# A change to a kernel

A Trainium2 kernel in raw Bass for eight cores. Each change is traced through the code before it is run; then its result is given, and at the end why.

## The inputs

From the reference program:

~~~python
D_MODEL = 1024
BATCH = 4
SEQ = 4096
DEPTH = 1
MEM_LEN = 256
EPS = 1e-6
CONV_WIDTH = CONV_HEADS = None
CONV_K = 3
CONV_GROUPS = 8
CONV_DIM = D_MODEL
GM_HEADS = 8
GM_HEAD_DIM = D_MODEL // GM_HEADS
GM_DIM = GM_HEADS * GM_HEAD_DIM
CHUNK = 128
MIX_DIM = CONV_DIM + GM_DIM
IN_DIM = 4 * CONV_DIM + 3 * GM_DIM
X_HEADS = 4
X_HEAD_DIM = D_MODEL // X_HEADS
kernel_name = "hybrid_shortconv_gmlp_memxattn_block"
def setup_inputs(seed: int = 0) -> dict:
    key = jax.random.key(seed)
    ks = jax.random.split(key, 20)
    f32 = jnp.float32
    L = DEPTH
    nrm = lambda k, shape, scale: jax.random.normal(k, shape, f32) * scale
    return {
        "x": nrm(ks[0], (BATCH, SEQ, D_MODEL), 1.0),
        "mem": nrm(ks[1], (BATCH, MEM_LEN, D_MODEL), 1.0),
        "norm_mix_g": 1.0 + nrm(ks[2], (L, D_MODEL), 0.02),
        "w_in": nrm(ks[3], (L, D_MODEL, IN_DIM), D_MODEL ** -0.5),
        "conv_w": nrm(ks[4], (L, CONV_K, CONV_DIM), CONV_K ** -0.5),
        "gm_ln_g": 1.0 + nrm(ks[5], (L, GM_DIM), 0.02),
        "gm_ln_b": nrm(ks[6], (L, GM_DIM), 0.02),
        "gm_ws": nrm(ks[7], (L, GM_HEADS, CHUNK, CHUNK), 0.5 * CHUNK ** -0.5),
        "gm_bs": 1.0 + nrm(ks[8], (L, GM_HEADS, CHUNK), 0.02),
        "w_out": nrm(ks[9], (L, MIX_DIM, D_MODEL), MIX_DIM ** -0.5),
        "norm_x_g": 1.0 + nrm(ks[10], (L, D_MODEL), 0.02),
        "norm_mem_g": 1.0 + nrm(ks[11], (L, D_MODEL), 0.02),
        "w_q": nrm(ks[12], (L, D_MODEL, D_MODEL), D_MODEL ** -0.5),
        "w_kv": nrm(ks[13], (L, D_MODEL, 2 * D_MODEL), D_MODEL ** -0.5),
        "w_xo": nrm(ks[14], (L, D_MODEL, D_MODEL), D_MODEL ** -0.5),
        "norm_final_g": 1.0 + nrm(ks[15], (D_MODEL,), 0.02),
    }
~~~

## The kernel

This version passes the check below. Parts that the changes do not touch are left out, as marked.

~~~python
import numpy as np
from contextlib import ExitStack
import concourse.bass as bass
import concourse.mybir as mybir
from concourse.bass_utils import run_bass_kernel_spmd
F32 = mybir.dt.float32
BF16 = mybir.dt.bfloat16
AF = mybir.ActivationFunctionType
ALU = mybir.AluOpType
EPS = 1e-6
NCORES = 8
TOK = 2048
NT = 16
D = 1024
NSLOT = 7
PF = 3
NXS = 12
NX1 = 4
NS2 = 3
REGB = 35200
W_EL = 8192
class Arena:
    def __init__(self, base_ap, nelem):
        self.base = base_ap
        self.n = nelem
        self.off = 0
    def alloc(self, free_shape, dtype):
        n = int(np.prod(free_shape))
        nb = n * (2 if dtype == F32 else 1)
        nb = (nb + 15) // 16 * 16
        assert self.off + nb <= self.n, ("arena overflow", self.off, nb, self.n)
# ... lines 32 to 43 left out
GROUPS = [(kind, 0, tg) for tg in range(4) for kind in ("gc", "xa", "za", "gb")]
# ... lines 45 to 49 left out
FOLD = [("M", k, hp) for k in range(8) for hp in range(2)] + [("O", c, cg) for c in range(8) for cg in range(2)]
def zb_groups(j):
    return [g for tg in range(4) for g in (("zb", j, tg), FOLD[4 * j + tg])]
def v_groups(i):
    return [("v", i, tt) for tt in range(4)]
def u_groups(i):
    return [("u", 4 * (i // 4) + hh, i % 4) for hh in range(4)]
# ... lines 57 to 62 left out
GNO = {g: n for n, g in enumerate(GROUPS)}
KNO = {}
# ... lines 65 to 67 left out
BLOCKS = [("gc", 0), ("xa", 0), ("za", 0), ("gb", 0)]
# ... lines 69 to 72 left out
BNO = {b: n for n, b in enumerate(BLOCKS)}
COL = {"gb": 0, "gc": 1024, "xa": 2048, "za": 3072, "u": 4096, "zb": 5120}
NORM = [0, 1, 2, 3, 16] + list(range(4, 16)) + [17, 18]
NPOS = {i: n + 1 for n, i in enumerate(NORM)}
ON_ACT = [i for i in NORM if i < 17 and i % 4 in (0, 3)]
ON_DVE = [i for i in NORM if i not in ON_ACT]
def build_program():
    nc = bass.Bass("TRN2", target_bir_lowering=False)
    def din(name, shape):
        return nc.dram_tensor(name, list(shape), F32, kind="ExternalInput").ap()
# ... lines 83 to 102 left out
    out_d = nc.dram_tensor("out", [TOK, D], F32, kind="ExternalOutput").ap()
# ... lines 104 to 108 left out
    with ExitStack() as es:
        def sb(name, shape, dt):
            return es.enter_context(nc.sbuf_tensor("sb_" + name, list(shape), dt))
        def sem(name):
            return es.enter_context(nc.semaphore("s_" + name))
# ... lines 114 to 127 left out
        psf = [es.enter_context(nc.psum_tensor("ps%d" % b, [128, 512], F32)) for b in range(8)]
# ... lines 129 to 132 left out
        wxo = wout[:, 8:16, :]
        wv = [wout[:, 4 * cg:4 * cg + 4, :].rearrange("p j n -> p (j n)").rearrange("p (k n) -> p k n", k=8)
              for cg in range(2)]
        vo = regB[:, 0:W_EL].rearrange("p (k n) -> p k n", k=8)
        ar = Arena(regB, REGB)
# ... lines 138 to 171 left out
        ar = Arena(regA, 16400)
        x1 = ar.alloc([NX1, 1024], F32)
        gfin = ar.alloc([1024], F32)
        x1b = ar.alloc([2, 1024], BF16)
        x1T = ar.alloc([2, 8, 128], BF16)
        sq2 = ar.alloc([1024], BF16)
        ar = Arena(regB, late_end + NSLOT * 1024)
        ar.off = late_end
        Pb = ar.alloc([2, 1024], BF16)
        PT = ar.alloc([2, 8, 128], BF16)
        ssa = ar.alloc([NS2], F32)
        ssb = ar.alloc([NS2], F32)
        tma = ar.alloc([NS2], F32)
        tmb = ar.alloc([NS2], F32)
        rsa = ar.alloc([NS2], F32)
        rsb = ar.alloc([NS2], F32)
        smx = ar.alloc([2, 4], F32)
        nmx = ar.alloc([2, 4], F32)
        den = ar.alloc([2, 4], F32)
        rden = ar.alloc([2, 4], F32)
        def xst(i):
            s = i % NXS if i < 16 else -(i - 15)
            return mixT[:, 4 + s, :].bitcast(F32)
        def tbank(i):
            return psT[4 + i % 4]
        def dst_of(i):
            if i < 16:
                return hT, 2 + i * 128, 0, 128
            if i == 16:
                return hT, 0, 126, 2
            return mT, (i - 17) * 128, 0, 128
        s_ident, s_gmixb, s_gmem, s_gx = sem("ident"), sem("gmixb"), sem("gmem"), sem("gx")
        s_convw, s_lng, s_lnb, s_bsb = sem("convw"), sem("lng"), sem("lnb"), sem("bsb")
        s_wsb, s_tril, s_gfin = sem("wsb"), sem("tril"), sem("gfin")
        s_x = {i: sem("x%d" % i) for i in NORM}
        s_wb = [sem("wb%d" % n) for n in range(NSLOT)]
        s_wkv = [sem("wkv%d" % n) for n in range(4)]
        s_wout = [sem("wout%d" % n) for n in range(4)]
        s_wqt, s_wxo = sem("wqt"), sem("wxo")
        s_wv = [sem("wv%d" % n) for n in range(2)]
        s_x1 = [sem("x1_%d" % n) for n in range(NX1)]
        s_st = [sem("st%d" % n) for n in range(NX1)]
        s_const = sem("const")
        s_sq, s_tms, s_rs, s_hn, s_T = sem("sq"), sem("tms"), sem("rs"), sem("hn"), sem("T")
        s_hTa, s_hTd = sem("hTa"), sem("hTd")
        s_mm = sem("mm")
        s_of = {k: sem("ev_" + k) for k in ("gc", "xa", "za", "gb", "zb", "v", "u", "k", "vt", "M", "O")}
        s_halo, s_gch, s_yh = sem("halo"), sem("gch"), sem("yh")
        s_cv, s_gbc, s_a = sem("cv"), sem("gbc"), sem("a")
        s_wsm, s_wsT, s_wct, s_wsum, s_rb = sem("wsm"), sem("wsT"), sem("wct"), sem("wsum"), sem("rb")
        s_st4, s_mv, s_t4, s_r4, s_p4, s_n4 = sem("st4"), sem("mv"), sem("t4"), sem("r4"), sem("p4"), sem("n4")
        s_ab, s_sp, s_spt, s_bu, s_b = sem("ab"), sem("sp"), sem("spt"), sem("bu"), sem("b")
        s_s1, s_xa1, s_sqa, s_tma, s_rsa = sem("s1"), sem("xa1"), sem("sqa"), sem("tma"), sem("rsa")
        s_xb, s_nT, s_tb, s_sc, s_mx, s_nb = sem("xb"), sem("nT"), sem("tb"), sem("sc"), sem("mx"), sem("nb")
        s_E, s_rd, s_P, s_PT, s_pt, s_xo = sem("E"), sem("rd"), sem("P"), sem("PT"), sem("pt"), sem("xo")
        s_xa2, s_sqb, s_tmb, s_rsb, s_fin = sem("xa2"), sem("sqb"), sem("tmb"), sem("rsb"), sem("fin")
        def back_of(i):
            return (s_hTa, ON_ACT.index(i) + 1) if i in ON_ACT else (s_hTd, ON_DVE.index(i) + 1)
        def n_act(upto):
            return len([i for i in ON_ACT if i in upto])
        def n_dve(upto):
            return len([i for i in ON_DVE if i in upto])
        def ringno(j, tg):
            return 4 * j + tg
        def head(m):
            return 4 * (m // 16) + m % 4, m // 4 % 4
        S1B, SCB, OUTB, XTB, PTB = (6, 7), (0, 1), (2, 3), 4, 5
        SPB = (3, 4, 5)
        def pe_transpose(e, i):
            e.wait_ge(s_hn, NPOS[i])
            before = [t for t in NORM[:NPOS[i] - 1] if t % 4 == i % 4]
            if before:
                gone, val = back_of(before[-1])
                e.wait_ge(gone, val)
            pT = tbank(i)
            for kc in range(8):
                ins = e.transpose(out=pT[:, kc * 128:(kc + 1) * 128], in_=hn[:, i % 4, kc * 128:(kc + 1) * 128],
                                  identity=ident[:])
            ins.then_inc(s_T, 1)
        def pe_bank(e, g):
            n = GNO[g]
            if n >= 3:
                was = GROUPS[n - 3]
                e.wait_ge(s_of[was[0]], KNO[was])
            return psf[n % 3]
        def pe_group(e, kind, j, tg):
            bi = BNO[kind, j]
            slot = bi % NSLOT
            if tg == 0:
                e.wait_ge(s_wb[slot], 16 * (bi // NSLOT + 1))
            ps = pe_bank(e, (kind, j, tg))
            for k in range(8):
                ins = e.matmul(out=ps[:, :], lhsT=wblk[:, slot, k, :], rhs=hT[:, k, 2 + tg * 512:2 + (tg + 1) * 512],
                               start=(k == 0), stop=(k == 7))
            ins.then_inc(s_mm, 1)
        def pe_halo(e, j):
            if j > 0:
                e.wait_ge(s_gch, j)
            for kind, off in (("gc", 0), ("xa", 2)):
                slot = BNO[kind, j] % NSLOT
                for k in range(8):
                    ins = e.matmul(out=psf[3][:, off:off + 2], lhsT=wblk[:, slot, k, :], rhs=hT[:, k, 0:2],
                                   start=(k == 0), stop=(k == 7))
            ins.then_inc(s_halo, 1)
        def pe_kv(e):
            e.wait_ge(s_hTd, len(ON_DVE))
            for n in range(16):
                kind, c = ("k", n) if n < 8 else ("vt", n - 8)
                if n % 4 == 0:
                    e.wait_ge(s_wkv[n // 4], 16)
                ps = pe_bank(e, (kind, c, 0))
                for k in range(8):
                    ins = e.matmul(out=ps[:, 0:256], lhsT=wkv[:, k, n * 128:(n + 1) * 128], rhs=mT[:, k, :],
                                   start=(k == 0), stop=(k == 7))
                ins.then_inc(s_mm, 1)
        def pe_fold(e, g):
            kind, a, b = g
            ps = pe_bank(e, g)
            if kind == "M":
# ... lines 291 to 293 left out
                for hh in range(2):
                    h = 2 * b + hh
                    for kk in range(2):
                        ins = e.matmul(out=ps[:, hh * 256:(hh + 1) * 256], lhsT=wqt[:, 2 * h + kk, a * 128:(a + 1) * 128],
                                       rhs=kT[:, 2 * h + kk, :], start=(kk == 0), stop=(kk == 1))
            else:
                if (a, b) == (0, 0):
                    e.wait_ge(s_wxo, 16)
                    e.wait_ge(s_of["vt"], 8)
                h, mt = divmod(a, 2)
                for kk in range(2):
                    ins = e.matmul(out=ps[:, :], lhsT=vT[:, 2 * h + kk, mt * 128:(mt + 1) * 128],
                                   rhs=wxo[:, 2 * h + kk, b * 512:(b + 1) * 512], start=(kk == 0), stop=(kk == 1))
            ins.then_inc(s_mm, 1)
        def pe_v(e, i):
            cg, tg = divmod(i, 4)
            if tg == 0:
                e.wait_ge(s_wv[cg], 16)
            for tt in range(4):
                ps = pe_bank(e, ("v", i, tt))
                lo = 2 + (4 * tg + tt) * 128
                for k in range(8):
                    ins = e.matmul(out=ps[:, :], lhsT=hT[:, k, lo:lo + 128], rhs=wv[cg][:, k, :],
                                   start=(k == 0), stop=(k == 7))
                ins.then_inc(s_mm, 1)
        def pe_sp(e, m):
            i, hh = divmod(m, 4)
            j, tg = head(m)
            e.wait_ge(s_ab, 16 * i + 12 + hh + 1)
            if m == 0:
                e.wait_ge(s_rb, 8)
            if m >= 3:
                e.wait_ge(s_spt, m - 2)
            for ck in range(4):
                ins = e.matmul(out=psf[SPB[m % 3]][:, ck * 128:(ck + 1) * 128],
                               lhsT=gv[i % 2][:, ck, hh * 128:(hh + 1) * 128], rhs=WcT[:, j, :], start=True, stop=True)
            ins.then_inc(s_sp, 1)
        def pe_s1(e, t, cg):
            if t >= 1:
                e.wait_ge(s_xa1, 2 * (t - 1) + cg + 1)
            if t % 4 == 0 and cg == 0:
                e.wait_ge(s_b, 4 * (4 + t // 4) + 4)
            for n, jc in enumerate((8, 9, 10, 11, 12, 13, 14, 15, 0, 1, 2, 3, 4, 5, 6, 7)):
                if t == 0 and cg == 0 and jc % 4 == 0:
                    e.wait_ge(s_wout[jc // 4], 16)
                ins = e.matmul(out=psf[S1B[cg]][:, :], lhsT=mixT[:, jc, t * 128:(t + 1) * 128],
                               rhs=wout[:, jc, cg * 512:(cg + 1) * 512], start=(n == 0), stop=(n == 15))
            ins.then_inc(s_s1, 1)
        def pe_xT(e, t):
            e.wait_ge(s_xb, t + 1)
            if t == 0:
                e.wait_ge(s_spt, 32)
            else:
                e.wait_ge(s_tb, t)
            for kc in range(8):
                ins = e.transpose(out=psT[4][:, kc * 128:(kc + 1) * 128], in_=x1b[:, t % 2, kc * 128:(kc + 1) * 128],
                                  identity=ident[:])
            ins.then_inc(s_nT, 1)
        def pe_scores(e, t, b):
            if b == 0:
                e.wait_ge(s_tb, t + 1)
            if t == 0:
                e.wait_ge(s_of["u"], 32)
                e.wait_ge(s_of["v"], 32)
            else:
                e.wait_ge(s_E, 4 * (t - 1) + 2 * b + 2)
            for k in range(8):
                ins = e.matmul(out=psf[SCB[b]][:, :], lhsT=x1T[:, t % 2, k, :], rhs=km[:, k, b * 512:(b + 1) * 512],
                               start=(k == 0), stop=(k == 7))
            ins.then_inc(s_sc, 1)
        def pe_PT(e, t):
            e.wait_ge(s_P, 4 * t + 4)
            if t > 0:
                e.wait_ge(s_pt, t)
            for c in range(8):
                ins = e.transpose(out=psT[5][:, c * 128:(c + 1) * 128], in_=Pb[:, t % 2, c * 128:(c + 1) * 128],
                                  identity=ident[:])
            ins.then_inc(s_PT, 1)
        def pe_out(e, t, cg):
            if cg == 0:
                e.wait_ge(s_pt, t + 1)
            if t >= 1:
                e.wait_ge(s_xa2, 2 * (t - 1) + cg + 1)
            for c in range(8):
                ins = e.matmul(out=psf[OUTB[cg]][:, :], lhsT=PT[:, t % 2, c, :], rhs=vo[:, c, cg * 512:(cg + 1) * 512],
                               start=(c == 0), stop=(c == 7))
            ins.then_inc(s_xo, 1)
        def pe_attention(e):
            pe_s1(e, 1, 0)
            pe_xT(e, 0)
            pe_s1(e, 1, 1)
            pe_scores(e, 0, 0)
            pe_scores(e, 0, 1)
            for n in range(2, NT - 1):
                pe_s1(e, n, 0)
                pe_PT(e, n - 2)
                pe_xT(e, n - 1)
                pe_s1(e, n, 1)
                pe_scores(e, n - 1, 0)
                pe_scores(e, n - 1, 1)
                if n < NT - 2:
                    pe_out(e, n - 2, 0)
                    pe_out(e, n - 2, 1)
            pe_s1(e, 15, 0)
            pe_xT(e, 14)
            pe_s1(e, 15, 1)
            pe_scores(e, 14, 0)
            pe_scores(e, 14, 1)
            pe_out(e, 12, 0)
            pe_xT(e, 15)
            pe_PT(e, 13)
            pe_out(e, 12, 1)
            pe_scores(e, 15, 0)
            pe_PT(e, 14)
            pe_scores(e, 15, 1)
            pe_out(e, 13, 0)
            pe_out(e, 13, 1)
            pe_PT(e, 15)
            pe_out(e, 14, 0)
            pe_out(e, 14, 1)
            pe_out(e, 15, 0)
            pe_out(e, 15, 1)
        def pe_prog(e):
            e.wait_ge(s_ident, 16)
            for i in (0, 1, 2, 3, 16):
                pe_transpose(e, i)
            for tg in range(4):
                done = NORM[:NORM.index(4 * tg + 3) + 1]
                e.wait_ge(s_hTa, n_act(done))
                e.wait_ge(s_hTd, n_dve(done))
                pe_group(e, "gc", 0, tg)
                pe_group(e, "xa", 0, tg)
                if tg < 3:
                    pe_transpose(e, 4 * tg + 4)
                    pe_transpose(e, 4 * tg + 5)
                pe_group(e, "za", 0, tg)
                if tg == 0:
                    e.wait_ge(s_hTa, n_act(NORM[:5]))
                    pe_halo(e, 0)
                if tg < 3:
                    pe_transpose(e, 4 * tg + 6)
                    pe_transpose(e, 4 * tg + 7)
                pe_group(e, "gb", 0, tg)
            pe_transpose(e, 17)
            pe_transpose(e, 18)
            for j in range(1, 8):
                if j == 3:
                    pe_kv(e)
                for tg in range(4):
                    pe_group(e, "gc", j, tg)
                    pe_group(e, "xa", j, tg)
                    if tg == 0:
                        pe_halo(e, j)
                if j == 4:
# ... lines 448 to 486 left out
        def act_square(e, i):
            n = NPOS[i]
            e.wait_ge(s_x[i], 16)
            if n >= 3:
                e.wait_ge(s_sq, n - 1)
            e.activation(out=sqj[:, n % 2, :], in_=xst(i), func=AF.Square,
                         accum_out=ss[:, n - 1:n]).then_inc(s_sq, 1)
        def act_back(e, i):
            dst, lo, src, n = dst_of(i)
            e.wait_ge(s_T, NPOS[i])
            pv = tbank(i).rearrange("p (k t) -> p k t", k=8)
            e.activation(out=dst[:, :, lo:lo + n], in_=pv[:, :, src:src + n], func=AF.Copy).then_inc(s_hTa, 1)
        def act_evict(e, g, out, func, width=512):
            n = GNO[g]
            e.wait_ge(s_mm, n + 1)
            e.activation(out=out, in_=psf[n % 3][:, 0:width], func=func).then_inc(s_of[g[0]], 1)
        def act_gc(e, j, tg):
            s = ringno(j, tg)
            if s >= 2:
                e.wait_ge(s_of["xa"], s - 1)
            act_evict(e, ("gc", j, tg), gcs[:, tg % 2, :], AF.Copy)
        def act_halo(e, j):
            e.wait_ge(s_halo, j + 1)
            if j > 0:
                e.wait_ge(s_yh, j)
            e.activation(out=gch[:, 0:4], in_=psf[3][:, 0:4], func=AF.Copy).then_inc(s_gch, 1)
        def act_gb(e, j, tg):
            s = ringno(j, tg)
            if s >= 2:
                e.wait_ge(s_gbc, s - 1)
            act_evict(e, ("gb", j, tg), gbs[:, tg % 2, :], AF.Copy)
        def act_v(e, i, tt):
            if i >= 2 and tt == 0:
                e.wait_ge(s_sp, 4 * (i - 2) + 4)
            act_evict(e, ("v", i, tt), gv[i % 2][:, tt, :], AF.Gelu_apprx_tanh)
        def act_u(e, m):
            if m >= 2:
                e.wait_ge(s_bu, m - 1)
            act_evict(e, ("u",) + head(m), gub[:, m % 2, :], AF.Gelu_apprx_tanh)
        def act_norm(e, i, lo, hi):
            for q in range(lo, hi):
                tt, hh = divmod(q, 4)
                if q == lo or q == 8:
                    e.wait_ge(s_n4, 2 * i + q // 8 + 1)
                piece = gv[i % 2][:, tt, hh * 128:(hh + 1) * 128]
                e.activation(out=piece, in_=piece, func=AF.Identity, scale=rs4[:, i % 2, q:q + 1],
                             bias=nmr[:, i % 2, q:q + 1]).then_inc(s_ab, 1)
        def act_sqa(e, t):
            e.wait_ge(s_xa1, 2 * t + 2)
            if t == 15:
                e.wait_ge(s_sqa, t)
            elif t >= 3:
                e.wait_ge(s_sqb, t - 2)
            elif t > 0:
                e.wait_ge(s_sqa, t)
            e.activation(out=sq2, in_=x1[:, t % NX1, :], func=AF.Square,
                         accum_out=ssa[:, t % NS2:t % NS2 + 1]).then_inc(s_sqa, 1)
        def act_sqb(e, t):
            e.wait_ge(s_xa2, 2 * t + 2)
            e.wait_ge(s_sqa, t + 3 if t < 12 else NT)
            if t > 12:
                e.wait_ge(s_sqb, t)
            e.activation(out=sq2, in_=x1[:, t % NX1, :], func=AF.Square,
                         accum_out=ssb[:, t % NS2:t % NS2 + 1]).then_inc(s_sqb, 1)
        def act_exp(e, t):
            for h in range(4):
                if h % 2 == 0:
                    e.wait_ge(s_nb, 2 * t + h // 2 + 1)
                if t >= 2 and h == 0:
                    e.wait_ge(s_PT, t - 1)
                e.activation(out=Pb[:, t % 2, h * 256:(h + 1) * 256],
                             in_=psf[SCB[h // 2]][:, (h % 2) * 256:(h % 2 + 1) * 256], func=AF.Exp,
                             scale=rsa[:, t % NS2:t % NS2 + 1], bias=nmx[:, t % 2, h:h + 1],
                             accum_out=den[:, t % 2, h:h + 1]).then_inc(s_E, 1)
        def act_PT(e, t):
            e.wait_ge(s_PT, t + 1)
            if t >= 2:
                e.wait_ge(s_xo, 2 * (t - 1))
            e.activation(out=PT[:, t % 2, :, :].rearrange("p c t -> p (c t)"), in_=psT[5][:, :],
                         func=AF.Copy).then_inc(s_pt, 1)
        def act_attention(e):
            for n in range(NT - 1):
                if n >= 3:
                    act_sqb(e, n - 3)
                if n >= 2:
                    act_PT(e, n - 2)
                act_sqa(e, n)
                if n >= 1:
                    act_exp(e, n - 1)
            act_sqa(e, 15)
            act_exp(e, 14)
            act_PT(e, 13)
            act_sqb(e, 12)
            act_PT(e, 14)
            act_exp(e, 15)
            act_PT(e, 15)
            act_sqb(e, 13)
            act_sqb(e, 14)
            act_sqb(e, 15)
        def act_prog(e):
            for i in (1, 3, 5, 7, 9, 11):
                e.dma_start(out=xst(i), in_=x_d[i * 128:(i + 1) * 128, :]).then_inc(s_x[i], 16)
            e.wait_ge(s_const, 1)
            e.activation(out=sqj[:, 1, 0:1], in_=mhalf[:, 0:1], func=AF.Square).then_inc(s_sq, 1)
            e.wait_ge(s_sq, 1)
        def act_main(e):
            for i in (0, 1, 2, 3, 16):
                act_square(e, i)
            act_back(e, 0)
            act_back(e, 3)
            act_back(e, 16)
            for i in range(4, 8):
                act_square(e, i)
            for tg in range(4):
                if tg == 1:
                    for i in range(12, 16):
                        act_square(e, i)
                act_gc(e, 0, tg)
                if tg < 3:
                    act_back(e, 4 * tg + 4)
                act_evict(e, ("za", 0, tg), mixT[:, 0, tg * 512:(tg + 1) * 512], AF.Silu)
                if tg == 0:
                    act_halo(e, 0)
                if tg < 3:
                    act_back(e, 4 * tg + 7)
                act_gb(e, 0, tg)
                if tg == 0:
                    for i in range(8, 12):
                        act_square(e, i)
                if tg == 2:
                    act_square(e, 17)
                    act_square(e, 18)
            e.wait_ge(s_hn, len(NORM))
            e.wait_ge(s_sq, len(NORM) + 1)
            for j in range(1, 8):
# ... lines 622 to 664 left out
        def dve_hn(e, i):
# ... lines 666 to 672 left out
            if i < 17:
                ins = e.scalar_tensor_tensor(out=hn[:, i % 4, :], in0=xst(i), scalar=rs[:, n - 1:n], in1=gmixb,
                                             op0=ALU.mult, op1=ALU.mult)
            else:
                ins = e.tensor_scalar(out=hn[:, i % 4, :], in0=xst(i), scalar1=rs[:, n - 1:n], scalar2=None, op0=ALU.mult)
            ins.then_inc(s_hn, 1)
        def dve_back(e, i):
            dst, lo, src, n = dst_of(i)
            e.wait_ge(s_T, NPOS[i])
            pv = tbank(i).rearrange("p (k t) -> p k t", k=8)
            if i < 17:
                ins = e.tensor_copy(out=dst[:, :, lo:lo + n], in_=pv[:, :, src:src + n])
            else:
                ins = e.tensor_tensor(out=dst[:, :, lo:lo + n], in0=pv[:, :, src:src + n],
                                      in1=gmem[:, :].unsqueeze(2).broadcast_to([128, 8, n]), op=ALU.mult)
            ins.then_inc(s_hTd, 1)
        def dve_y(e, j, tg):
            n = GNO["xa", j, tg]
            s = ringno(j, tg)
            e.wait_ge(s_of["gc"], s + 1)
            e.wait_ge(s_mm, n + 1)
            if j >= 2 and tg == 0:
                e.wait_ge(s_cv, 12 * (j - 1))
            e.tensor_tensor(out=ybuf[:, j % 2, 2 + tg * 512:2 + (tg + 1) * 512], in0=psf[n % 3][:, :],
                            in1=gcs[:, tg % 2, :], op=ALU.mult).then_inc(s_of["xa"], 1)
        def dve_yh(e, j):
            e.wait_ge(s_gch, j + 1)
            e.tensor_tensor(out=ybuf[:, j % 2, 0:2], in0=gch[:, 0:2], in1=gch[:, 2:4], op=ALU.mult).then_inc(s_yh, 1)
# ... lines 701 to 722 left out
        def dve_fold(e, g):
# ... lines 724 to 727 left out
            if g == ("O", 0, 0):
                e.wait_ge(s_a, 32)
            e.wait_ge(s_mm, n + 1)
            if kind == "M":
                ins = e.tensor_scalar(out=km[:, a, b * 512:(b + 1) * 512], in0=psf[n % 3][:, :], scalar1=gx[:, a:a + 1],
                                      scalar2=None, op0=ALU.mult)
            else:
                ins = e.tensor_copy(out=vo[:, a, b * 512:(b + 1) * 512], in_=psf[n % 3][:, :])
            ins.then_inc(s_of[kind], 1)
        def dve_sp(e, m):
            j, tg = head(m)
            mix = mixT[:, 8 + j, tg * 512:(tg + 1) * 512]
            e.wait_ge(s_sp, m + 1)
            if m >= 2:
                e.wait_ge(s_b, m - 1)
            e.scalar_tensor_tensor(out=spt[:, m % 2, :].rearrange("p (c t) -> p c t", c=4),
                                   in0=psf[SPB[m % 3]][:, :].rearrange("p (c t) -> p c t", c=4), scalar=lng[:, j:j + 1],
                                   in1=Rb[:, j, :].unsqueeze(1).broadcast_to([128, 4, 128]),
                                   op0=ALU.mult, op1=ALU.add).then_inc(s_spt, 1)
            e.wait_ge(s_spt, m + 1)
            e.wait_ge(s_bu, m + 1)
            e.tensor_tensor(out=mix, in0=mix, in1=spt[:, m % 2, :], op=ALU.mult).then_inc(s_b, 1)
        def dve_stats(e, i, tt):
            par = i % 2
            e.wait_ge(s_of["v"], 4 * i + tt + 1)
            if i >= 2 and tt == 0:
                e.wait_ge(s_mv, 16 * (i - 1))
                e.wait_ge(s_n4, 2 * (i - 1))
            for hh in range(4):
                e.bn_stats(out=stt[:, par, 4 * tt + hh, :],
                           in_=gv[par][:, tt, hh * 128:(hh + 1) * 128]).then_inc(s_st4, 1)
            e.wait_ge(s_st4, 16 * i + 4 * tt + 4)
            for hh in range(4):
                e.bn_aggr(out=mvv[:, par, 4 * tt + hh, :], in_=stt[:, par, 4 * tt + hh, :]).then_inc(s_mv, 1)
        def dve_add1(e, t, cg):
            if cg == 0:
                e.wait_ge(s_x1[t % NX1], 16 * (t // NX1 + 1))
            e.wait_ge(s_s1, 2 * t + cg + 1)
            e.tensor_tensor(out=x1[:, t % NX1, cg * 512:(cg + 1) * 512], in0=psf[S1B[cg]][:, :],
                            in1=x1[:, t % NX1, cg * 512:(cg + 1) * 512], op=ALU.add).then_inc(s_xa1, 1)
        def dve_cast(e, t):
            e.wait_ge(s_xa1, 2 * t + 2)
            if t >= 2:
                e.wait_ge(s_nT, t - 1)
            e.tensor_copy(out=x1b[:, t % 2, :], in_=x1[:, t % NX1, :]).then_inc(s_xb, 1)
        def dve_xT(e, t):
            e.wait_ge(s_nT, t + 1)
            if t >= 2:
                e.wait_ge(s_sc, 2 * (t - 1))
            e.tensor_copy(out=x1T[:, t % 2, :, :].rearrange("p k t -> p (k t)"), in_=psT[4][:, :]).then_inc(s_tb, 1)
        def dve_max(e, t, b):
            e.wait_ge(s_sc, 2 * t + b + 1)
            e.tensor_reduce(out=smx[:, t % 2, 2 * b:2 * b + 2],
                            in_=psf[SCB[b]][:, :].rearrange("p (h m) -> p h m", h=2), op=ALU.max,
                            axis=mybir.AxisListType.X).then_inc(s_mx, 1)
            e.wait_ge(s_mx, 2 * t + b + 1)
            if b == 0:
                e.wait_ge(s_rsa, t + 1)
            e.tensor_scalar(out=nmx[:, t % 2, 2 * b:2 * b + 2], in0=smx[:, t % 2, 2 * b:2 * b + 2],
                            scalar1=rsa[:, t % NS2:t % NS2 + 1], scalar2=-1.0, op0=ALU.mult,
                            op1=ALU.mult).then_inc(s_nb, 1)
        def dve_share(e, t):
            for b in range(2):
                e.wait_ge(s_E, 4 * t + 2 * b + 2)
                e.reciprocal(out=rden[:, t % 2, 2 * b:2 * b + 2], in_=den[:, t % 2, 2 * b:2 * b + 2]).then_inc(s_rd, 1)
                e.wait_ge(s_rd, 2 * t + b + 1)
                for h in (2 * b, 2 * b + 1):
                    e.tensor_scalar(out=Pb[:, t % 2, h * 256:(h + 1) * 256], in0=Pb[:, t % 2, h * 256:(h + 1) * 256],
                                    scalar1=rden[:, t % 2, h:h + 1], scalar2=None, op0=ALU.mult).then_inc(s_P, 1)
        def dve_add2(e, t, cg):
            e.wait_ge(s_xo, 2 * t + cg + 1)
            e.tensor_tensor(out=x1[:, t % NX1, cg * 512:(cg + 1) * 512], in0=psf[OUTB[cg]][:, :],
                            in1=x1[:, t % NX1, cg * 512:(cg + 1) * 512], op=ALU.add).then_inc(s_xa2, 1)
        def dve_fin(e, t):
            if t == 0:
                e.wait_ge(s_gfin, 16)
            e.wait_ge(s_rsb, t + 1)
            e.scalar_tensor_tensor(out=x1[:, t % NX1, :], in0=x1[:, t % NX1, :], scalar=rsb[:, t % NS2:t % NS2 + 1],
                                   in1=gfin, op0=ALU.mult, op1=ALU.mult).then_inc(s_fin, 1)
        def dve_attention(e):
            for n in range(NT - 1):
                dve_add1(e, n, 0)
                if n >= 1:
                    dve_xT(e, n - 1)
                if n >= 3:
                    dve_fin(e, n - 3)
                dve_add1(e, n, 1)
                dve_cast(e, n)
                if n >= 1:
                    dve_max(e, n - 1, 0)
                    dve_max(e, n - 1, 1)
                if 2 <= n < NT - 2:
                    dve_add2(e, n - 2, 0)
                    dve_add2(e, n - 2, 1)
                if n >= 1:
                    dve_share(e, n - 1)
            dve_add1(e, 15, 0)
            dve_xT(e, 14)
            dve_add1(e, 15, 1)
            dve_cast(e, 15)
            dve_max(e, 14, 0)
            dve_max(e, 14, 1)
            dve_add2(e, 12, 0)
            dve_xT(e, 15)
            dve_share(e, 14)
            dve_add2(e, 12, 1)
            dve_max(e, 15, 0)
            dve_max(e, 15, 1)
            dve_share(e, 15)
            dve_add2(e, 13, 0)
            dve_add2(e, 13, 1)
            dve_fin(e, 12)
            dve_add2(e, 14, 0)
            dve_add2(e, 14, 1)
            dve_fin(e, 13)
            dve_add2(e, 15, 0)
            dve_add2(e, 15, 1)
            dve_fin(e, 14)
            dve_fin(e, 15)
        def dve_prog(e):
            for i in (0, 1, 2, 3):
                dve_hn(e, i)
            dve_back(e, 1)
            dve_back(e, 2)
            dve_hn(e, 16)
            for i in range(4, 8):
                dve_hn(e, i)
            for tg in range(4):
                dve_y(e, 0, tg)
                if tg == 0:
                    dve_yh(e, 0)
                if tg < 3:
                    dve_back(e, 4 * tg + 5)
                    dve_back(e, 4 * tg + 6)
                if tg == 1:
                    for i in range(12, 16):
                        dve_hn(e, i)
                dve_conv(e, 0, tg)
                if tg == 0:
                    for i in range(8, 12):
                        dve_hn(e, i)
# ... lines 869 to 911 left out
        def pool_rs(e, i):
            n = NPOS[i]
            e.wait_ge(s_sq, n + 1)
            e.tensor_scalar(out=tms[:, n - 1:n], in0=ss[:, n - 1:n], scalar1=1.0 / D, scalar2=EPS, op0=ALU.mult,
                            op1=ALU.add).then_inc(s_tms, 1)
            e.wait_ge(s_tms, n)
            e.tensor_tensor(out=rs[:, n - 1:n], in0=tms[:, n - 1:n], in1=mhalf[:, 0:1], op=ALU.pow).then_inc(s_rs, 1)
        def pool_blocks(e, lo, hi):
            for bi in range(lo, min(hi, len(BLOCKS))):
                slot = bi % NSLOT
                if bi >= NSLOT:
                    kind, j = BLOCKS[bi - NSLOT]
                    last = GNO[kind, j, 3] + 1
                    if kind == "xa" and j == 0:
                        e.wait_ge(s_halo, 1)
                    e.wait_ge(s_mm, last)
# ... lines 928 to 931 left out
        def pool_mix(e, j, tg):
            s = ringno(j, tg)
            mix = mixT[:, j, tg * 512:(tg + 1) * 512]
            e.wait_ge(s_gbc, s + 1)
            e.wait_ge(s_of["za"], s + 1)
            e.tensor_tensor(out=mix, in0=mix, in1=gbc[:, tg % 2, :], op=ALU.mult).then_inc(s_a, 1)
# ... lines 938 to 954 left out
        def pool_u(e, m):
            j, tg = head(m)
            mix = mixT[:, 8 + j, tg * 512:(tg + 1) * 512]
            e.wait_ge(s_of["u"], m + 1)
            e.tensor_tensor(out=mix, in0=mix, in1=gub[:, m % 2, :], op=ALU.mult).then_inc(s_bu, 1)
        def pool_wout(e, g):
            e.dma_start(out=wout[:, 4 * g:4 * g + 4, :], in_=w_out_v[:, 4 * g:4 * g + 4, :]).then_inc(s_wout[g], 16)
        def pool_rsa(e, t):
            sl = t % NS2
            e.wait_ge(s_sqa, t + 1)
            if t >= 3:
                e.wait_ge(s_E, 4 * (t - 2))
            e.tensor_scalar(out=tma[:, sl:sl + 1], in0=ssa[:, sl:sl + 1], scalar1=256.0 / D, scalar2=256.0 * EPS,
                            op0=ALU.mult, op1=ALU.add).then_inc(s_tma, 1)
            e.wait_ge(s_tma, t + 1)
            e.tensor_tensor(out=rsa[:, sl:sl + 1], in0=tma[:, sl:sl + 1], in1=mhalf[:, 0:1],
                            op=ALU.pow).then_inc(s_rsa, 1)
        def pool_rsb(e, t):
            sl = t % NS2
            e.wait_ge(s_sqb, t + 1)
            if t >= 3:
                e.wait_ge(s_fin, t - 2)
            e.tensor_scalar(out=tmb[:, sl:sl + 1], in0=ssb[:, sl:sl + 1], scalar1=1.0 / D, scalar2=EPS, op0=ALU.mult,
                            op1=ALU.add).then_inc(s_tmb, 1)
            e.wait_ge(s_tmb, t + 1)
            e.tensor_tensor(out=rsb[:, sl:sl + 1], in0=tmb[:, sl:sl + 1], in1=mhalf[:, 0:1],
                            op=ALU.pow).then_inc(s_rsb, 1)
        def pool_prog(e):
# ... lines 983 to 1004 left out
            for j in range(1, 8):
                for half in range(2):
# ... lines 1007 to 1009 left out
                    if gi <= 4:
                        cg = gi - 1
                        e.dma_start(out=wkv[:, :, cg * 512:(cg + 1) * 512],
                                    in_=w_kv_v[:, :, cg * 512:(cg + 1) * 512]).then_inc(s_wkv[cg], 16)
                    if gi == 2:
                        e.dma_start(out=wsb.rearrange("p h s -> p (h s)"), in_=ws_d).then_inc(s_wsb, 16)
# ... lines 1016 to 1025 left out
            for j in range(8):
                pool_blocks(e, loaded, bi + 1 + PF)
                loaded = max(loaded, min(bi + 1 + PF, len(BLOCKS)))
                if j == 4:
                    e.wait_ge(s_mm, GNO["M", 7, 1] + 1)
                    for cg in range(2):
                        e.dma_start(out=wv[cg], in_=w_v_v[:, :, cg * 512:(cg + 1) * 512]).then_inc(s_wv[cg], 16)
                bi += 1
            pool_stats(e, 0, 0)
# ... lines 1035 to 1037 left out
            pool_wout(e, 2)
            pool_wout(e, 3)
            pool_stats(e, 1, 0)
            pool_stats(e, 1, 1)
            for i in range(8):
                for hh in range(4):
                    pool_u(e, 4 * i + hh)
                if i == 2:
                    e.wait_ge(s_mm, GNO["v", 3, 3] + 1)
                    pool_wout(e, 0)
                if i == 3:
                    pool_blocks(e, len(BLOCKS) - 1, len(BLOCKS))
                if i < 6:
                    pool_stats(e, i + 2, 0)
                    pool_stats(e, i + 2, 1)
                if i == 5:
                    e.wait_ge(s_mm, GNO["v", 7, 3] + 1)
                    pool_wout(e, 1)
            for n in range(NT - 1):
                if n >= 3:
                    pool_rsb(e, n - 3)
                pool_rsa(e, n)
            pool_rsa(e, 15)
            for t in range(12, NT):
                pool_rsb(e, t)
        def sp_x(e, i):
            if i < 16:
                if i >= NXS:
                    e.wait_ge(s_hn, NPOS[i - NXS])
                e.dma_start(out=xst(i), in_=x_d[i * 128:(i + 1) * 128, :]).then_inc(s_x[i], 16)
            elif i == 16:
                e.dma_start(out=xst(i), in_=xh_d).then_inc(s_x[i], 16)
            else:
                e.dma_start(out=xst(i), in_=mem_d[(i - 17) * 128:(i - 16) * 128, :]).then_inc(s_x[i], 16)
        def sp_x1(e, t):
            xl = t % NX1
            if t >= NX1:
                e.wait_ge(s_st[xl], 16 * (t // NX1))
            e.dma_start(out=x1[:, xl, :], in_=x_d[t * 128:(t + 1) * 128, :]).then_inc(s_x1[xl], 16)
        def sp_store(e, t):
            xl = t % NX1
            e.wait_ge(s_fin, t + 1)
            e.dma_start(out=out_d[t * 128:(t + 1) * 128, :], in_=x1[:, xl, :]).then_inc(s_st[xl], 16)
        def sp_prog(e):
            sp_x(e, 0)
            e.dma_start(out=gmixb, in_=gmixb_d).then_inc(s_gmixb, 16)
            for i in (2, 16, 4, 6):
                sp_x(e, i)
            e.dma_start(out=gmem[:], in_=gmem_d).then_inc(s_gmem, 16)
            e.dma_start(out=gx[:], in_=gx_d).then_inc(s_gx, 16)
            e.dma_start(out=convw[:], in_=convw_d).then_inc(s_convw, 16)
            e.dma_start(out=lng[:], in_=lng_d).then_inc(s_lng, 16)
            e.dma_start(out=lnb[:], in_=lnb_d).then_inc(s_lnb, 16)
            e.dma_start(out=Rb.rearrange("p h s -> p (h s)"), in_=bsb_d).then_inc(s_bsb, 16)
            for i in (8, 10, 12, 13, 14, 15, 17, 18):
                sp_x(e, i)
            e.wait_ge(s_mm, len(GROUPS))
            for t in range(2):
                sp_x1(e, t)
            e.dma_start(out=gfin, in_=gfin_d).then_inc(s_gfin, 16)
            for t in range(2, NX1):
                sp_x1(e, t)
            for t in range(NT):
                sp_store(e, t)
                if t + NX1 < NT:
                    sp_x1(e, t + NX1)
            for xl in range(NX1):
                e.wait_ge(s_st[xl], 16 * (NT // NX1))
        with nc.Block() as block:
            @block.tensor
            def _(e):
                pe_prog(e)
            @block.scalar
            def _(e):
                act_prog(e)
                act_main(e)
            @block.vector
            def _(e):
                dve_prog(e)
            @block.gpsimd
            def _(e):
                pool_prog(e)
            @block.sync
            def _(e):
                sp_prog(e)
    return nc
_CACHE = {}
def _prep_inputs(inp):
    f = lambda a: np.ascontiguousarray(np.asarray(a, dtype=np.float32))
    x = f(inp["x"])
    mem = f(inp["mem"])
    vec8 = lambda v: f(np.asarray(v, dtype=np.float32).reshape(8, 128).T)
    common = {
        "w_in": f(np.concatenate([np.asarray(inp["w_in"][0], dtype=np.float32)[:, :5120],
                                  np.asarray(inp["w_in"][0], dtype=np.float32)[:, 6144:]], axis=1)
                  .reshape(8, 128, 48, 128).transpose(2, 1, 0, 3).reshape(48 * 128, D)),
        "w_v": f(np.asarray(inp["w_in"][0], dtype=np.float32)[:, 5120:6144]),
        "w_out": f(inp["w_out"][0]),
        "w_qt": f(np.asarray(inp["w_q"][0], dtype=np.float32).T),
        "w_kv": f(inp["w_kv"][0]),
        "w_xo": f(inp["w_xo"][0]),
        "gx": vec8(inp["norm_x_g"][0]),
        "gmem": vec8(inp["norm_mem_g"][0]),
        "gfin": f(np.broadcast_to(np.asarray(inp["norm_final_g"], dtype=np.float32)[None, :], (128, D))),
        "gmixb": f(np.broadcast_to(np.asarray(inp["norm_mix_g"][0], dtype=np.float32)[None, :], (128, D))),
        "convw": f(np.asarray(inp["conv_w"][0], dtype=np.float32).reshape(3, 8, 128).transpose(2, 1, 0).reshape(128, 24)),
        "lng": vec8(inp["gm_ln_g"][0]),
        "lnb": vec8(inp["gm_ln_b"][0]),
        "ws": f(np.asarray(inp["gm_ws"][0], dtype=np.float32).transpose(1, 0, 2).reshape(128, 1024)),
# ... lines 1147 to 1163 left out
def kernel(**inputs):
    in_maps = _prep_inputs(inputs)
    if "nc" not in _CACHE:
        _CACHE["nc"] = build_program()
    nc = _CACHE["nc"]
    res = run_bass_kernel_spmd(nc, in_maps, core_ids=list(range(NCORES)))
    out = np.empty((4, 4096, D), dtype=np.float32)
    for c in range(NCORES):
        b, half = divmod(c, 2)
        out[b, half * TOK:(half + 1) * TOK] = np.asarray(res.results[c]["out"], dtype=np.float32)
    return out
~~~

## The check

Each version is built for the chip and then run in the instruction-level simulator with its race detector on. The run must end, and the outputs must be finite and agree with the reference within bounds. A version can fail by a data race, a semaphore race, a deadlock, NaN or inf, wrong values, a read of memory that it has not written, or a refusal by the build. The simulator fills memory that was never written with NaN and refuses most reads of bytes that still belong to an earlier tile.

## Change 1, to the kernel above

~~~diff
--- before.py
+++ after.py
@@ -224,6 +224,7 @@
         s_s1, s_xa1, s_sqa, s_tma, s_rsa = sem("s1"), sem("xa1"), sem("sqa"), sem("tma"), sem("rsa")
         s_xb, s_nT, s_tb, s_sc, s_mx, s_nb = sem("xb"), sem("nT"), sem("tb"), sem("sc"), sem("mx"), sem("nb")
         s_E, s_rd, s_P, s_PT, s_pt, s_xo = sem("E"), sem("rd"), sem("P"), sem("PT"), sem("pt"), sem("xo")
+        s_dx, s_dp = [sem("dx0"), sem("dx1")], [sem("dp0"), sem("dp1")]
         s_xa2, s_sqb, s_tmb, s_rsb, s_fin = sem("xa2"), sem("sqb"), sem("tmb"), sem("rsb"), sem("fin")
         def back_of(i):
             return (s_hTa, ON_ACT.index(i) + 1) if i in ON_ACT else (s_hTd, ON_DVE.index(i) + 1)
@@ -341,17 +342,16 @@
             ins.then_inc(s_s1, 1)
         def pe_xT(e, t):
             e.wait_ge(s_xb, t + 1)
-            if t == 0:
-                e.wait_ge(s_spt, 32)
-            else:
-                e.wait_ge(s_tb, t)
+            e.wait_ge(s_spt, 32)
             for kc in range(8):
                 ins = e.transpose(out=psT[4][:, kc * 128:(kc + 1) * 128], in_=x1b[:, t % 2, kc * 128:(kc + 1) * 128],
                                   identity=ident[:])
             ins.then_inc(s_nT, 1)
         def pe_scores(e, t, b):
-            if b == 0:
-                e.wait_ge(s_tb, t + 1)
+            if b == 0 and t < 15:
+                e.wait_ge(s_dx[t % 2], 16 * (t // 2 + 1))
+            if b == 0 and t == 15:
+                e.wait_ge(s_tb, 1)
             if t == 0:
                 e.wait_ge(s_of["u"], 32)
                 e.wait_ge(s_of["v"], 32)
@@ -363,15 +363,17 @@
             ins.then_inc(s_sc, 1)
         def pe_PT(e, t):
             e.wait_ge(s_P, 4 * t + 4)
-            if t > 0:
-                e.wait_ge(s_pt, t)
+            if t == 15:
+                e.wait_ge(s_pt, 1)
             for c in range(8):
                 ins = e.transpose(out=psT[5][:, c * 128:(c + 1) * 128], in_=Pb[:, t % 2, c * 128:(c + 1) * 128],
                                   identity=ident[:])
             ins.then_inc(s_PT, 1)
         def pe_out(e, t, cg):
-            if cg == 0:
-                e.wait_ge(s_pt, t + 1)
+            if cg == 0 and t < 14:
+                e.wait_ge(s_dp[t % 2], 16 * (t // 2 + 1))
+            if cg == 0 and t >= 14:
+                e.wait_ge(s_pt, t - 13)
             if t >= 1:
                 e.wait_ge(s_xa2, 2 * (t - 1) + cg + 1)
             for c in range(8):
@@ -380,14 +382,11 @@
             ins.then_inc(s_xo, 1)
         def pe_attention(e):
             pe_s1(e, 1, 0)
-            pe_xT(e, 0)
             pe_s1(e, 1, 1)
             pe_scores(e, 0, 0)
             pe_scores(e, 0, 1)
             for n in range(2, NT - 1):
                 pe_s1(e, n, 0)
-                pe_PT(e, n - 2)
-                pe_xT(e, n - 1)
                 pe_s1(e, n, 1)
                 pe_scores(e, n - 1, 0)
                 pe_scores(e, n - 1, 1)
@@ -395,13 +394,11 @@
                     pe_out(e, n - 2, 0)
                     pe_out(e, n - 2, 1)
             pe_s1(e, 15, 0)
-            pe_xT(e, 14)
             pe_s1(e, 15, 1)
             pe_scores(e, 14, 0)
             pe_scores(e, 14, 1)
             pe_out(e, 12, 0)
             pe_xT(e, 15)
-            pe_PT(e, 13)
             pe_out(e, 12, 1)
             pe_scores(e, 15, 0)
             pe_PT(e, 14)
@@ -553,29 +550,25 @@
                 if h % 2 == 0:
                     e.wait_ge(s_nb, 2 * t + h // 2 + 1)
                 if t >= 2 and h == 0:
-                    e.wait_ge(s_PT, t - 1)
+                    e.wait_ge(s_dp[t % 2], 16 * (t // 2))
                 e.activation(out=Pb[:, t % 2, h * 256:(h + 1) * 256],
                              in_=psf[SCB[h // 2]][:, (h % 2) * 256:(h % 2 + 1) * 256], func=AF.Exp,
                              scale=rsa[:, t % NS2:t % NS2 + 1], bias=nmx[:, t % 2, h:h + 1],
                              accum_out=den[:, t % 2, h:h + 1]).then_inc(s_E, 1)
         def act_PT(e, t):
-            e.wait_ge(s_PT, t + 1)
-            if t >= 2:
-                e.wait_ge(s_xo, 2 * (t - 1))
+            e.wait_ge(s_PT, t - 13)
+            e.wait_ge(s_xo, 2 * (t - 1))
             e.activation(out=PT[:, t % 2, :, :].rearrange("p c t -> p (c t)"), in_=psT[5][:, :],
                          func=AF.Copy).then_inc(s_pt, 1)
         def act_attention(e):
             for n in range(NT - 1):
                 if n >= 3:
                     act_sqb(e, n - 3)
-                if n >= 2:
-                    act_PT(e, n - 2)
                 act_sqa(e, n)
                 if n >= 1:
                     act_exp(e, n - 1)
             act_sqa(e, 15)
             act_exp(e, 14)
-            act_PT(e, 13)
             act_sqb(e, 12)
             act_PT(e, 14)
             act_exp(e, 15)
@@ -768,12 +761,11 @@
         def dve_cast(e, t):
             e.wait_ge(s_xa1, 2 * t + 2)
             if t >= 2:
-                e.wait_ge(s_nT, t - 1)
+                e.wait_ge(s_dx[t % 2], 16 * (t // 2))
             e.tensor_copy(out=x1b[:, t % 2, :], in_=x1[:, t % NX1, :]).then_inc(s_xb, 1)
         def dve_xT(e, t):
-            e.wait_ge(s_nT, t + 1)
-            if t >= 2:
-                e.wait_ge(s_sc, 2 * (t - 1))
+            e.wait_ge(s_nT, 1)
+            e.wait_ge(s_sc, 2 * (t - 1))
             e.tensor_copy(out=x1T[:, t % 2, :, :].rearrange("p k t -> p (k t)"), in_=psT[4][:, :]).then_inc(s_tb, 1)
         def dve_max(e, t, b):
             e.wait_ge(s_sc, 2 * t + b + 1)
@@ -807,8 +799,6 @@
         def dve_attention(e):
             for n in range(NT - 1):
                 dve_add1(e, n, 0)
-                if n >= 1:
-                    dve_xT(e, n - 1)
                 if n >= 3:
                     dve_fin(e, n - 3)
                 dve_add1(e, n, 1)
@@ -822,7 +812,6 @@
                 if n >= 1:
                     dve_share(e, n - 1)
             dve_add1(e, 15, 0)
-            dve_xT(e, 14)
             dve_add1(e, 15, 1)
             dve_cast(e, 15)
             dve_max(e, 14, 0)
@@ -1078,6 +1067,16 @@
             xl = t % NX1
             e.wait_ge(s_fin, t + 1)
             e.dma_start(out=out_d[t * 128:(t + 1) * 128, :], in_=x1[:, xl, :]).then_inc(s_st[xl], 16)
+        def sp_xT(e, t):
+            e.wait_ge(s_xb, t + 1)
+            if t >= 2:
+                e.wait_ge(s_sc, 2 * (t - 1))
+            e.dma_start_transpose(out=x1T[:, t % 2, :, :], in_=x1b[:, t % 2, :]).then_inc(s_dx[t % 2], 16)
+        def sp_PT(e, t):
+            e.wait_ge(s_P, 4 * t + 4)
+            if t >= 2:
+                e.wait_ge(s_xo, 2 * (t - 1))
+            e.dma_start_transpose(out=PT[:, t % 2, :, :], in_=Pb[:, t % 2, :]).then_inc(s_dp[t % 2], 16)
         def sp_prog(e):
             sp_x(e, 0)
             e.dma_start(out=gmixb, in_=gmixb_d).then_inc(s_gmixb, 16)
@@ -1097,10 +1096,17 @@
             e.dma_start(out=gfin, in_=gfin_d).then_inc(s_gfin, 16)
             for t in range(2, NX1):
                 sp_x1(e, t)
-            for t in range(NT):
+            for n in range(NT):
+                if 2 <= n:
+                    sp_PT(e, n - 2)
+                if n >= 3:
+                    sp_store(e, n - 3)
+                if n < NT - 1:
+                    sp_xT(e, n)
+                if 3 <= n < NT - 1:
+                    sp_x1(e, n + 1)
+            for t in range(NT - 3, NT):
                 sp_store(e, t)
-                if t + NX1 < NT:
-                    sp_x1(e, t + NX1)
             for xl in range(NX1):
                 e.wait_ge(s_st[xl], 16 * (NT // NX1))
         with nc.Block() as block:
~~~

### Trace

1. Hunks in order.
 - Four semaphores are added, in the lists `s_dx` and `s_dp`.
 - `pe_xT` always waits `s_spt` 32 and drops `s_tb`.
 - `pe_scores` waits `s_dx[t % 2]` for t<15 and `s_tb` 1 for t=15.
 - `pe_PT` waits `s_pt` 1 only at t=15.
 - `pe_out` waits `s_dp` for t<14 and `s_pt` t-13 after that.
 - `pe_attention` keeps `pe_xT(15)`, `pe_PT(14)` and `pe_PT(15)`.
 - `act_exp` guards Pb by `s_dp`. `act_PT` waits `s_PT` t-13, and only t=14, 15 remain.
 - `dve_cast` guards x1b by `s_dx`. `dve_xT` remains for t=15 only.
 - `sp_xT` and `sp_PT` are new `dma_start_transpose` calls, and the SP loop is reordered.

2. Semaphore budget. The printed list counts to about 121 semaphores, and four more give about 125. The Trainium skill's overview gives the 256 on the core, of which some are reserved, so the space is likely there.

3. Counts on `s_dx`. Even t (0 to 14) gives eight transposes, odd t (1 to 13) gives seven.
 - `pe_scores(0)` asks dx[0]≥16; t=7 asks dx[1]≥64 (t=1,3,5,7); t=14 asks dx[0]≥128, the eighth.
 - `dve_cast(2)` asks dx[0]≥16; `dve_cast(15)` asks dx[1]≥112, seven transposes.
 - Can two transposes in flight share one semaphore? `sp_xT(t+2)` waits `s_xb` t+3, and that cast waited for `s_dx` of t. Only one is outstanding per parity, so each threshold has one meaning.

4. Counts on `s_dp`. t=0..13 gives seven per parity.
 - `pe_out(12)` asks dp[0]≥112 and `pe_out(13)` asks dp[1]≥112.
 - `act_exp(2)` asks dp[0]≥16; `act_exp(15)` asks dp[1]≥112, which is PT(13).
 - `sp_PT(t+2)` needs `s_P`, hence exp(t+2), hence dp of t. Again one is outstanding.

5. Overwrites of the transposed buffers.
 - `sp_xT(t)` waits `s_sc` 2(t-1), which is both score halves of t-2, the last readers of that x1T slot.
 - `sp_PT(t)` waits `s_xo` 2(t-1), both output halves of t-2.
 - `dve_xT(15)` waits `s_sc` 28, so scores(13) are done. `act_PT(14)` waits `s_xo` 26 and `act_PT(15)` waits 28.

6. The PE tail.
 - `s_nT` is raised once, by `pe_xT(15)`; `dve_xT(15)` waits 1 and raises `s_tb` to 1, which scores(15,0) awaits.
 - `pe_PT(14)` makes `s_PT` 1, `act_PT(14)` makes `s_pt` 1, `pe_PT(15)` waits that 1 before rewriting bank 5, and `act_PT(15)` waits `s_PT` 2.
 - `pe_out(14)` asks 1 and `pe_out(15)` asks 2. The numbers agree.

7. Removed waits: `pe_xT(0)` carried `s_spt` 32. Does `pe_out(0,1)`, which writes bank 3, now race with the last `dve_sp` read there? `pe_out(0)` follows scores(0), which wait dx[0] 16. That DMA waited `s_xb` 1 from `dve_cast(0)` inside `dve_attention`.
 `dve_sp(31)` itself contains `e.wait_ge(s_spt, m + 1)` = 32, and `dve_attention` contains no `dve_sp`. The call site is among the left-out lines of `dve_prog`, but `pe_s1(12)` needs `s_b` 32, so with `dve_sp(31)` behind `dve_attention` even the passing kernel would hang. The order therefore still reaches PE through SP. Bank 2 is covered by the `s_of["u"]` and `s_of["v"]` waits of 32 in scores(0).

8. den and rden. exp(t) overwrites den[t%2], which share(t-2) reads. The old `s_PT` chain covered it; now `s_dp` of t-2 follows `s_P`, which follows the reciprocal reads. nmx is rewritten by max(t) after share(t-2) waited `s_E`. Both stay ordered.

9. SP is one in-order queue, so is there a cycle? Trip n issues PT(n-2), store(n-3), xT(n), x1(n+1).
 - n=0, 1: xT(0) and xT(1) need casts of preloaded x1 slots 0 and 1.
 - n=2: PT(0) needs share(0), in DVE trip 1, which needs scores(0) and xT(0). xT(2) needs cast(2), which needs dx[0] 16.
 - n=3: PT(1) needs share(1) in DVE trip 2, behind add2(0), which needs out(0) and PT(0), already issued. store(0) needs fin(0) in DVE trip 3, which needs sqb(0) in ACT trip 3 (`s_sqa` 3, `xa2` 2). xT(3) needs cast(3), after fin(0). x1(4) waits st[0] 16.
 - n=4: PT(2) needs share(2) in DVE trip 3, with scores(2) fed by xT(2). store(1) needs fin(1), behind add1(4,0), which needs x1(4), issued in trip 3.

10. Last trips. n=14: PT(12) needs share(12) from DVE trip 13; store(11) needs fin(11) in DVE trip 14, where add2(11) ran in trip 13; xT(14); x1(15) waits st[3] 48, stores 3, 7, 11. n=15: PT(13) needs share(13) from DVE trip 14, and `s_xo` 24 from out(11) in PE trip 13. store(12) follows, then stores 13 to 15.
 No later PE item needs a DMA behind store(12). ACT's sqb(12) waits `xa2` 26; add2(12,1) follows share(14), which needs only exp(14), issued earlier. No cycle is found.

11. First write of new DMA targets over old data. x1T lies in regA and PT in regB. SP has passed `e.wait_ge(s_mm, len(GROUPS))` before any transpose, so every group matmul has completed. `alloc` is left out, so the older layouts cannot be fully named. Pb and x1b are fully written (`s_P` 4t+4, `s_xb`) before each read.

12. Legality of the transpose. The Trainium skill's DMA page asks for SP or ACT issue, an SBUF destination, a 2-byte dtype, a partition count that is a multiple of 16, and 32-byte alignment. All data are BF16 with 128 partitions. x1T starts 8192+2048+2048 = 12288 elements into regA, and its slots are 1024 elements (2048 bytes). PT's offset rests on late_end and on rounding to 16 elements, which is 32 bytes.
 The X-bar corruption rule concerns two streams; here only SP transposes, and the other DMAs are ordinary copies.

13. Shape. in_ is [128, 1024] and out is [128, 8, 128]. The consumer needs out[p,k,t] = in[t, k*128+p], a block transpose. The Trainium skill does not say how the builder maps a three-dimensional output; the natural reading, row f of the transpose at block f // 128 and partition f % 128, is what scores and out use. This could only fail as H or F.

14. Weighing. All counts, reuse guards and the SP order close. The riskiest access is the DMA write of PT and x1T; `s_xo` 2(t-1) and `s_sc` 2(t-1) close it against earlier readers. The remaining risk is the builder's acceptance and mapping of the 3-D transpose output. A pass is forecast.

Verdict before the run: it passes the check (chance of passing: 74 in 100).

### Result

The version passed the check. It also gave the right result on a Trainium2 chip.

## Why change 1 passed

A near version failed with a semaphore race:

~~~text
SemaphoreRace: SP (I-7536) increments semaphore 216:s_dx from 16 to 32 and is not ordered after PE (I-3002)'s wait for it >= 16, which can be met by SP (I-7534) (incremented it to 16) and also by this update: on hardware the wait may pass after either.
~~~

From that version to this one:

~~~diff
--- before.py
+++ after.py
@@ -225,5 +225,5 @@
         s_xb, s_nT, s_tb, s_sc, s_mx, s_nb = sem("xb"), sem("nT"), sem("tb"), sem("sc"), sem("mx"), sem("nb")
         s_E, s_rd, s_P, s_PT, s_pt, s_xo = sem("E"), sem("rd"), sem("P"), sem("PT"), sem("pt"), sem("xo")
-        s_dx, s_dp = sem("dx"), sem("dp")
+        s_dx, s_dp = [sem("dx0"), sem("dx1")], [sem("dp0"), sem("dp1")]
         s_xa2, s_sqb, s_tmb, s_rsb, s_fin = sem("xa2"), sem("sqb"), sem("tmb"), sem("rsb"), sem("fin")
         def back_of(i):
@@ -350,5 +350,5 @@
         def pe_scores(e, t, b):
             if b == 0 and t < 15:
-                e.wait_ge(s_dx, 16 * (t + 1))
+                e.wait_ge(s_dx[t % 2], 16 * (t // 2 + 1))
             if b == 0 and t == 15:
                 e.wait_ge(s_tb, 1)
@@ -372,5 +372,5 @@
         def pe_out(e, t, cg):
             if cg == 0 and t < 14:
-                e.wait_ge(s_dp, 16 * (t + 1))
+                e.wait_ge(s_dp[t % 2], 16 * (t // 2 + 1))
             if cg == 0 and t >= 14:
                 e.wait_ge(s_pt, t - 13)
@@ -551,5 +551,5 @@
                     e.wait_ge(s_nb, 2 * t + h // 2 + 1)
                 if t >= 2 and h == 0:
-                    e.wait_ge(s_dp, 16 * (t - 1))
+                    e.wait_ge(s_dp[t % 2], 16 * (t // 2))
                 e.activation(out=Pb[:, t % 2, h * 256:(h + 1) * 256],
                              in_=psf[SCB[h // 2]][:, (h % 2) * 256:(h % 2 + 1) * 256], func=AF.Exp,
@@ -762,5 +762,5 @@
             e.wait_ge(s_xa1, 2 * t + 2)
             if t >= 2:
-                e.wait_ge(s_dx, 16 * (t - 1))
+                e.wait_ge(s_dx[t % 2], 16 * (t // 2))
             e.tensor_copy(out=x1b[:, t % 2, :], in_=x1[:, t % NX1, :]).then_inc(s_xb, 1)
         def dve_xT(e, t):
@@ -1072,10 +1072,10 @@
             if t >= 2:
                 e.wait_ge(s_sc, 2 * (t - 1))
-            e.dma_start_transpose(out=x1T[:, t % 2, :, :], in_=x1b[:, t % 2, :]).then_inc(s_dx, 16)
+            e.dma_start_transpose(out=x1T[:, t % 2, :, :], in_=x1b[:, t % 2, :]).then_inc(s_dx[t % 2], 16)
         def sp_PT(e, t):
             e.wait_ge(s_P, 4 * t + 4)
             if t >= 2:
                 e.wait_ge(s_xo, 2 * (t - 1))
-            e.dma_start_transpose(out=PT[:, t % 2, :, :], in_=Pb[:, t % 2, :]).then_inc(s_dp, 16)
+            e.dma_start_transpose(out=PT[:, t % 2, :, :], in_=Pb[:, t % 2, :]).then_inc(s_dp[t % 2], 16)
         def sp_prog(e):
             sp_x(e, 0)
~~~

It could most easily have broken at the first `s_dx` wait in `pe_scores`: two transposes can be in flight, and a wait for 16 must mean tile 0 alone.

The near version had one `s_dx`. Its message has SP's second increment, 16 to 32, not ordered after a PE wait for 16. That is the wait of `pe_scores(e, 0, 0)`, the only one on PE that asks `s_dx` for 16. `sp_xT(e, 1)` waits only `s_xb` 2, because its `s_sc` wait starts at t = 2, and `dve_cast(1)` needs only `pe_s1(1)`, which PE runs before that wait, so nothing holds it behind the wait, nor behind the increment of `sp_xT(e, 0)` that the wait counts. By the code, the single `s_dp` had the same shape only at the tail, against `pe_out(e, 12, 0)` and `act_exp(e, 14)` and their waits for 208 (not run to a message): `sp_PT(e, 13)` needs only `s_P` 56, from `dve_share(13)`, and `s_xo` 24. DVE runs `dve_share(13)` before `dve_add2(12)`, so neither those waits nor the increment of `sp_PT(e, 12)` is ordered before it. Earlier, `sp_PT(e, 1)` does not follow `act_exp(e, 2)` and its wait for 16, but it follows `pe_out(0)` through `dve_add2(0)` in DVE order, and so the increment which that wait counts; that is safe.

Here `then_inc(s_dx[t % 2], 16)` sends tile 1 to the other semaphore. The next increment of `s_dx[0]` is tile 2. It waits `s_sc` 2, so scores(0) and its wait are past, and `s_xb` 3, so `dve_cast(2)` has passed its own wait for 16. On `s_dp`, `s_xo` 2 and `s_P` 12 do the same for `pe_out(0)` and `act_exp(2)`.

The rule behind the message: an increment that could also meet a wait must be ordered after it, or after the increments that the wait counts. The Trainium skill's DMA page agrees: two DMAs in flight on one semaphore can fill the count early, so each in-flight slot needs its own.

The trace in hindsight. The forecast was right. Steps 3 and 4 decided it: one transpose outstanding per parity, "so each threshold has one meaning". The recount gives 121 printed semaphores plus 4, eight and seven transposes on `s_dx`, seven and seven on `s_dp`. Step 3 orders tile 2 only behind `dve_cast(2)`; the order after PE's own wait comes directly from `s_sc` 2(t-1), which step 5 lists solely as an overwrite guard (it also holds through `dve_max(0, 1)`, which DVE runs before `dve_cast(2)`). Steps 7 and 11 lean on left-out lines (`dve_prog`, `alloc`), and step 12's PT alignment on the unseen late_end; step 13 guessed the 3-D block mapping. The pass and the right result on the chip settle that mapping and the builder's acceptance.

To carry over. When engine transposes are replaced by double-buffered DMA transposes, check for each wait on their completion semaphore that the next increment of that same semaphore is ordered after the wait or after the increments that the wait counts; where two in flight would break that, one semaphore per slot is a cure.
